# A change to a kernel

A Trainium2 kernel in raw Bass. Each change is traced through the code before it is run; then its result is given, and at the end why.

## The inputs

From the reference program:

~~~python
D_MODEL = 1024
BATCH = 1
SEQ = 512
DEPTH = 1
CHUNK = 64
MIX_WIDTH = D_MODEL
HEAD_DIM = 64
CONV_WIDTH = MIX_WIDTH // 2
RWKV_WIDTH = MIX_WIDTH - CONV_WIDTH
CONV_GROUPS = CONV_WIDTH // HEAD_DIM
RWKV_HEADS = RWKV_WIDTH // HEAD_DIM
CONV_K = 3
DECAY_LORA = 64
AAA_LORA = 64
GATE_LORA = 128
N_EXPERTS = 32
TOP_K = 4
D_FF = D_MODEL
SWIGLU_LIMIT = 7.0
SWIGLU_ALPHA = 1.702
MOE_BLOCK = 128
NORM_EPS = 1e-5
GN_EPS = HEAD_DIM * 1e-5
CONV_COLS = 3 * CONV_WIDTH
RWKV_COLS = 3 * RWKV_WIDTH + DECAY_LORA + AAA_LORA + GATE_LORA
IN_COLS = CONV_COLS + RWKV_COLS
kernel_name = "hymba_conv_rwkv7_moe_encoder"
_drawn_inputs = setup_inputs
def setup_inputs(seed: int = 0) -> dict:
    key = jax.random.key(seed)
    ks = jax.random.split(key, 26)
    f32 = jnp.float32
    L = DEPTH
    def nrm(k, shape, scale):
        return jax.random.normal(k, shape, f32) * scale
    def gain(k, shape):
        return 1.0 + 0.02 * jax.random.normal(k, shape, f32)
    return {
        "x": nrm(ks[0], (BATCH, SEQ, D_MODEL), 1.0),
        "w_in": nrm(ks[1], (L, D_MODEL, IN_COLS), D_MODEL ** -0.5),
        "conv_w": nrm(ks[2], (L, CONV_K, CONV_WIDTH), CONV_K ** -0.5),
        "conv_norm_g": gain(ks[3], (L, CONV_WIDTH)),
        "rwkv_mu": jax.random.uniform(ks[4], (L, RWKV_COLS), f32, 0.0, 1.0),
        "w0": jax.random.uniform(ks[5], (L, RWKV_WIDTH), f32, -6.0, 0.0),
        "w_up": nrm(ks[6], (L, DECAY_LORA, RWKV_WIDTH), 0.5 * DECAY_LORA ** -0.5),
        "a0": nrm(ks[7], (L, RWKV_WIDTH), 0.5),
        "a_up": nrm(ks[8], (L, AAA_LORA, RWKV_WIDTH), 0.5 * AAA_LORA ** -0.5),
        "g_up": nrm(ks[9], (L, GATE_LORA, RWKV_WIDTH), GATE_LORA ** -0.5),
        "k_k": 0.85 + 0.05 * jax.random.normal(ks[10], (L, RWKV_WIDTH), f32),
        "k_a": 1.0 + 0.05 * jax.random.normal(ks[11], (L, RWKV_WIDTH), f32),
        "r_k": nrm(ks[12], (L, RWKV_HEADS, HEAD_DIM), 0.1),
        "gn_w": gain(ks[13], (L, RWKV_WIDTH)),
        "gn_b": nrm(ks[14], (L, RWKV_WIDTH), 0.01),
        "w_out": nrm(ks[15], (L, MIX_WIDTH, D_MODEL), MIX_WIDTH ** -0.5),
        "norm_mix_g": gain(ks[16], (L, D_MODEL)),
        "norm_ffn_g": gain(ks[17], (L, D_MODEL)),
        "w_router": nrm(ks[18], (L, D_MODEL, N_EXPERTS), D_MODEL ** -0.5),
        "b_router": nrm(ks[19], (L, N_EXPERTS), 0.01),
        "w_gu": nrm(ks[20], (L, N_EXPERTS, D_MODEL, 2 * D_FF), D_MODEL ** -0.5),
        "b_gu": nrm(ks[21], (L, N_EXPERTS, 2 * D_FF), 0.01),
        "w_down": nrm(ks[22], (L, N_EXPERTS, D_FF, D_MODEL), D_FF ** -0.5),
        "b_down": nrm(ks[23], (L, N_EXPERTS, D_MODEL), 0.01),
        "norm_final_g": gain(ks[24], (D_MODEL,)),
    }
def setup_inputs(seed=0):
    import zlib
    import numpy as np
    out = dict(_drawn_inputs(seed))
    spreads = {}
    factors = {'gn_b': 3.642, 'b_gu': 8.0, 'b_down': 8.0, 'norm_final_g': 2.855}
    for name, (base, spread) in spreads.items():
        noise = np.random.default_rng([zlib.crc32(name.encode()), seed]).standard_normal(out[name].shape)
        drawn = base * np.exp(spread * noise) if base else spread * noise
        out[name] = __import__('jax').numpy.asarray(drawn.astype(out[name].dtype))
    for name, factor in factors.items():
        out[name] = (out[name] * factor).astype(out[name].dtype)
    return out
~~~

## The kernel

This version passes the check below. Parts that the changes do not touch are left out, as marked.

~~~python
import concourse.bass as bass
from concourse import mybir
from contextlib import ExitStack
F32 = mybir.dt.float32
BF16 = mybir.dt.bfloat16
I32 = mybir.dt.int32
ALU = mybir.AluOpType
ACT = mybir.ActivationFunctionType
AX = mybir.AxisListType
P = 128
D = 1024
KD = D // P
T = 512
NT = T // P
NJ = 4
C = 64
NCH = T // C
NCP = NCH // 2
# ... lines 19 to 26 left out
NQ = 26
GQ = 2
NG = NQ // GQ
Q_R, Q_K, Q_V, Q_WA, Q_G, Q_U, Q_B, Q_C = 0, 4, 8, 12, 13, 14, 18, 22
PC_GMIX, PC_GFFN, PC_CW, PC_CG, PC_MU = 0, 8, 16, 28, 32
# ... lines 32 to 38 stand in the diff
FAR = 1.0e6
def build(nc, x, w_in, pcol, consts, iota, wa_up, g_up, w_out, w_router, b_router,
          w_gu, b_gu, w_down, b_down, g_final, out):
    h2_dram = nc.dram_tensor("h2_scratch", (T, D), F32, kind="Internal").ap()
    y_dram = nc.dram_tensor("y_scratch", (T * TOPK, D), F32, kind="Internal").ap()
    ctx = ExitStack()
    with ctx:
        def sb(name, shape, dt=F32):
            return ctx.enter_context(nc.sbuf_tensor(name, shape, dt))
        def sem(name):
            return ctx.enter_context(nc.semaphore(name))
        ring = sb("weight_ring", [P, 24 * 1024])
# ... lines 51 to 53 left out
        mats = sb("tables", [P, M_N, P])
        pc = sb("channel_params", [P, PC_N])
        small = sb("small", [P, 64])
        psum = ctx.enter_context(nc.psum_tensor("psum", [P, 8 * 512], F32))
        def bank(b, lo=0, hi=512):
            return psum[:, b * 512 + lo:b * 512 + hi]
        ident = mats[:, M_ID, :]
        head_ones = mats[:, M_HEAD, :]
        ones = mats[:, M_ONE, :]
        eps_c = small[:, 0:1]
        gneps_c = small[:, 1:2]
# ... lines 65 to 69 left out
        oT = hT[:, 0:4, :]
        tmpo = hT[:, 4:8, :]
        pT = area[:, 8192:8192 + NQ * T].rearrange("p (q t) -> p q t", q=NQ)
# ... lines 73 to 84 left out
        LL, QB, MT, QK, TI, UI, XI, LB = (mat(n) for n in range(8))
        def row(n):
            return ring[:, n * 512:(n + 1) * 512]
        atm, btm, ktm, vtm, mv, u0, wt, sa = (row(n) for n in range(8))
# ... lines 89 to 94 stand in the diff
        pend = small[:, 8:8 + NJ * NCH].rearrange("p (j c) -> p j c", j=NJ)
        wout_sb = wdn_sb
        xr = area[:, 0:4096].rearrange("p (a n) -> p a n", a=NT)
        h2T = area[:, 4096:8192].rearrange("p (k t) -> p k t", k=KD)
# ... lines 99 to 116 left out
        iot = sb("iota_tables", [P, 512])
# ... lines 118 to 137 left out
        row1, row0 = (sb(f"row_of_y{n}", [P, 1], I32) for n in (1, 0))
        rowc = sb("row_now", [P, 1], I32)
        ints = sb("block_ints", [P, 96], I32)
# ... lines 141 to 173 stand in the diff
        dn_used = [sem(f"w_down_used{k}") for k in range(KD - 1)]
        (s_sel, s_idx, s_row, s_bsel, s_cur, s_gath, s_scat, s_xt, s_xti, s_dn, s_y) = (sem(n) for n in (
            "slots_selected", "slot_index_out", "slot_rows_ready", "bias_selected", "slot_data_current",
            "gathered", "scattered", "x_transposed", "xinT_ready", "down_done", "y_ready"))
        s_gm, s_sg, s_at, s_ate = ([sem(f"{n}{h}") for h in range(2)] for n in (
            "gate_min_ready", "sigmoid_ready", "act_transposed", "actT_ready"))
        pool_turns = sem("pool_turns")
        s_gu = [sem(f"gate_up_done{h}") for h in range(2)]
        s_act = [sem(f"act_ready{h}") for h in range(2)]
        fills = {}
        per_bank = [0] * 8
# ... lines 185 to 196 stand in the diff
            for at_g, kinds in ((LORA_AT, ("w", "a")), (NORM_AT, ("kk", "bonus"))):
                for kind in kinds if g == at_g else ():
                    for j in range(NJ):
                        plan((kind, j), 4 + j)
            for q in range(g * GQ, (g + 1) * GQ):
                plan(("p", q), q % 4)
        for cp in range(NCP):
            for n in range(4):
                plan(("tm", cp, n), n)
            for name, b in (("L1", 4), ("LT", 6), ("MT", 0), ("QB", 2), ("QK", 4)):
                for par in range(2):
                    plan((name, cp, par), b + par)
            if cp > 0:
                plan(("mean", cp - 1), 0)
            for lev in range(NLEV):
                for par in range(2):
                    plan(("X", cp, lev, par), 6 + par)
                for par in range(2):
# ... lines 215 to 220 stand in the diff
            plan(("o", cp), 4)
            for c in (2 * cp, 2 * cp + 1):
# ... lines 223 to 237 stand in the diff
                for n in range(2):
                    plan(("x2", a, n), X2_BANK[a] + n)
            if a > 1:
                for m in after_x2(a):
                    for n in range(2):
                        plan(("h2T", m, n), H2_BANK[m] + n)
                    plan(("lgT", m), H2_BANK[m])
        for b, name in ((6, "lg"), (7, "rank"), (0, "cnt")):
            plan((name,), b)
        def fill(name):
            b, n = fills[name]
            if n > 1:
                nc.tensor.wait_ge(free[b], n - 1)
            return b
        def filled(eng, name):
            b, n = fills[name]
            eng.wait_ge(full[b], n)
            return b
# ... lines 256 to 259 left out
        block = ctx.enter_context(nc.Block())
        @block.sync
        def _(sp):
# ... lines 263 to 269 stand in the diff
                b = g % 4
                if g >= 4:
                    sp.wait_ge(w_used[b], g // 4)
# ... lines 273 to 278 stand in the diff
                sp.dma_start(xr[:, a, :], xv[:, a, :]).then_inc(ld_xr, 16)
            sp.wait_ge(o_ready, NCP)
            sp.wait_ge(conv_done, NJ)
            for n in range(3):
                sp.dma_start(bstage[n * E:(n + 1) * E, 0:2 * FF], b_gu).then_inc(ld_bias, 16)
                sp.dma_start(bstage[n * E:(n + 1) * E, 2 * FF:2 * FF + D], b_down).then_inc(ld_bias, 16)
            sp.dma_start(wr_sb, w_router.rearrange("(k p) e -> p k e", p=P)).then_inc(ld_wr, 16)
# ... lines 286 to 289 left out
            for k in range(KD):
                if k == 6:
                    sp.wait_ge(bias_ready, 1)
                sp.dma_start(wgu_sb[:, k, :], gu_rows(0, k)).then_inc(gu_in[k], 16)
            for a in range(NT):
                sp.wait_ge(h2_ready, a + 1)
                sp.dma_start(h2_dram[a * P:(a + 1) * P, :], h2[:, a, :]).then_inc(h2_stored, 16)
            for k in range(KD):
                sp.dma_start(wdn_sb[:, k, :], down_rows(0, k)).then_inc(dn_in[k], 16)
            def expert_weights(i, e):
                for k in range(KD):
                    sp.wait_ge(gu_used[k], i)
                    sp.dma_start(wgu_sb[:, k, :], gu_rows(e, k)).then_inc(gu_in[k], 16)
                for k in range(KD):
                    if k < KD - 1:
                        sp.wait_ge(dn_used[k], i)
                    else:
                        sp.wait_ge(s_dn, i + 1)
                    sp.dma_start(wdn_sb[:, k, :], down_rows(e, k)).then_inc(dn_in[k], 16)
            with sp.Fori(1, E) as i:
                expert_weights(i, i)
            sp.wait_ge(routed, 1)
# ... lines 312 to 316 left out
            sp.wait_ge(h2_stored, 16 * NT)
            sp.dma_start(gfin, g_final.to_broadcast((P, D))).then_inc(ld_gf, 16)
            sp.wait_ge(moe_done, 1)
            yv = y_dram.rearrange("(a p k) n -> p a (k n)", p=P, k=TOPK)
            for a in range(NT):
                sp.dma_start(ring[:, a * 4096:(a + 1) * 4096], yv[:, a, :]).then_inc(ld_y[a], 16)
            ov = out.rearrange("(a p) n -> p a n", p=P)
            for a in range(NT):
                sp.wait_ge(fin_ready, a + 1)
                sp.dma_start(ov[:, a, :], xr[:, a, :]).then_inc(out_stored, 16)
            sp.wait_ge(out_stored, 16 * NT)
        @block.gpsimd
        def _(pool):
# ... lines 330 to 334 left out
            pool.drain().then_inc(init_done, 1)
            def conv(j):
# ... lines 337 to 350 left out
                pool.tensor_tensor(z, u, u, ALU.mult).then_inc(conv_y, 1)
            def conv_norm(j):
                pool.wait_ge(conv_inv, j + 1)
# ... lines 354 to 358 left out
                pool.drain().then_inc(conv_done, 1)
            pool.wait_ge(ld_par, 96)
            pool.wait_ge(p_ready, NQ)
            pool.wait_ge(cm_ready, 1)
            for cp in range(NCP):
                for lev in range(NLEV):
                    if lev == 0:
                        pool.wait_ge(l_ready, cp + 1)
                    else:
                        filled(pool, ("X", cp, lev - 1, 1))
                    m = mats[:, M_LEV + lev:M_LEV + lev + 1, :].to_broadcast((P, NH, P))
                    pool.tensor_tensor(LB, LL, m, ALU.mult).then_inc(lb_ready, 1)
                    if lev < 2 and 2 * cp + lev < NCH - 1:
                        c = 2 * cp + lev
                        if c >= 2:
                            pool.wait_ge(st_ready, c - 1)
                        pool.tensor_tensor(pcm[c % 2], head_ones.rearrange("p (o v) -> p o v", o=1).to_broadcast((P, NJ, P)),
                                           pend[:, :, c:c + 1].to_broadcast((P, NJ, P)), ALU.mult).then_inc(pcm_ready, 1)
# ... lines 377 to 384 stand in the diff
                rows = slice(n * E, (n + 1) * E)
                pool.drain()
                pool.tensor_copy(bparts[rows, :], bstage[rows, :])
# ... lines 388 to 394 left out
            last.then_inc(bias_ready, 1)
            def small(i):
                return pool.value_load(ints[0:1, bass.ds(i + 32, 1)], min_val=0, max_val=1)
            def gather(halves):
                src = h2_dram.rearrange("t (f n) -> (t f) n", f=2) if halves else h2_dram
                pool.indirect_dma_start(xg[:, 0:D // 2] if halves else xg, None, src,
                                        bass.IndirectOffsetOnAxis(ap=rown[:, 0:1], axis=0),
                                        bounds_check=src.shape[0] - 1, oob_is_err=False).then_inc(s_gath, 16)
            def scatter(halves):
                dst = y_dram.rearrange("t (f n) -> (t f) n", f=2) if halves else y_dram
                pool.indirect_dma_start(dst, bass.IndirectOffsetOnAxis(ap=rowc[:, 0:1], axis=0),
                                        yb[:, 0:D // 2] if halves else yb, None,
                                        bounds_check=dst.shape[0] - 1, oob_is_err=False).then_inc(s_scat, 16)
# ... lines 408 to 421 left out
            pool.wait_ge(h2_stored, 16 * NT)
            pool.wait_ge(routed, 1)
# ... lines 424 to 446 left out
        def _(act):
# ... lines 448 to 451 left out
            for a in range(NT):
# ... lines 453 to 455 left out
                nc.scalar.activation(rs[:, a:a + 1], ssq[:, a:a + 1], ACT.Sqrt, scale=1.0 / D,
                                     bias=eps_c).then_inc(root_done, 1)
            act.wait_ge(ld_par, 96)
            for k in range(1, KD, 2):
                b = filled(act, ("hT", k))
                nc.scalar.activation(hT[:, k, :], bank(b), ACT.Copy, scale=col(PC_GMIX + k)).then_inc(free[b], 1)
            def evacuate_p(q):
                b = filled(act, ("p", q))
                nc.scalar.activation(pT[:, q, :], bank(b), ACT.Copy).then_inc(free[b], 1)
                act.drain().then_inc(p_ready, 1)
            act.wait_ge(root_done, NT)
            for q in range(Q_G + 2):
                evacuate_p(q)
            act.wait_ge(q_ready, 14)
            nc.scalar.activation(pT[0:64, Q_WA, :], pT[0:64, Q_WA, :], ACT.Tanh)
            nc.scalar.activation(pT[:, Q_G, :], pT[:, Q_G, :], ACT.Sigmoid).then_inc(lora_in, 1)
            for q in range(Q_G + 2, GQ * LORA_AT):
                evacuate_p(q)
            for kind, dst, bias_at, done in (("w", ldec, PC_W0, sig_ready), ("a", bt, PC_A0, a_ready)):
                for j in range(NJ):
                    b = filled(act, (kind, j))
                    nc.scalar.activation(dst[:, j, :], bank(b), ACT.Sigmoid, bias=col(bias_at + j)).then_inc(free[b], 1)
                act.drain().then_inc(done, 1)
            act.wait_ge(kr_ready, 1)
            nc.scalar.activation(dbuf, at, ACT.Square).then_inc(kksq_ready, 1)
            for q in range(GQ * LORA_AT, GQ * NORM_AT):
                evacuate_p(q)
                if q == GQ * LORA_AT + 1:
                    act.wait_ge(cx_ready, 1)
                    nc.scalar.activation(ldec, ldec, ACT.Exp)
            for j in range(NJ):
                b = filled(act, ("kk", j))
                nc.scalar.activation(dbuf[:, j, :], bank(b), ACT.Sqrt).then_inc(free[b], 1)
            act.drain().then_inc(kkroot_ready, 1)
            act.wait_ge(kmod_ready, 1)
            nc.scalar.activation(e2, cdec, ACT.Exp, scale=-1.0)
            for q in range(GQ * NORM_AT, NQ):
                evacuate_p(q)
                if q == NQ - 3:
                    act.wait_ge(e1_free, 1)
                    nc.scalar.activation(dbuf, cdec, ACT.Exp).then_inc(e_ready, 1)
            def cols3(t, cp):
                return t[:, :, cp * P:(cp + 1) * P]
            def bank3(b):
                return bank(b).rearrange("p (j t) -> p j t", j=NJ)
            def scan_squares(cp):
                act.wait_ge(centred, cp + 1)
# ... lines 503 to 509 stand in the diff
                    b = filled(act, ("tm", cp, n))
                    nc.scalar.activation(dst, bank(b), ACT.Copy).then_inc(free[b], 1)
                act.drain().then_inc(tm_ready, 2)
                for par in range(2):
                    b = filled(act, ("L1", cp, par))
                    nc.scalar.activation(LL[:, par * 4:par * 4 + 4, :], bank3(b), ACT.Copy).then_inc(free[b], 1)
                act.drain().then_inc(l_ready, 1)
                for lev in range(NLEV):
                    for par in range(2):
                        b = filled(act, ("X", cp, lev, par))
                        nc.scalar.activation(XI[:, par * 4:par * 4 + 4, :], bank3(b), ACT.Copy).then_inc(free[b], 1)
                        act.drain().then_inc(x_ready, 1)
                    if cp > 0 and lev == 0:
# ... lines 523 to 535 stand in the diff
                act.drain().then_inc(o_ready, 1)
            scan_squares(last_cp)
            scan_root(last_cp)
            for a in range(NT):
                act.wait_ge(x2_ready, a + 1)
                nc.scalar.activation(h2[:, a, :], xr[:, a, :], ACT.Square, accum_out=ssq[:, a:a + 1])
                act.drain()
                nc.scalar.activation(rs[:, a:a + 1], ssq[:, a:a + 1], ACT.Sqrt, scale=1.0 / D,
                                     bias=eps_c).then_inc(root2_done, 1)
            act.wait_ge(shift_ready, 1)
            nc.scalar.activation(gate, t_b, ACT.Exp).then_inc(exp_ready, 1)
# ... lines 547 to 550 left out
            def act_block(i):
                small = act.value_load(ints[0:1, bass.ds(i + 32, 1)], min_val=0, max_val=1)
                with act.If(small > 0):
                    sigmoid(i, 0).then_inc(s_sg[0], 1)
                    act.wait_ge(s_at[0], i + 1)
                    nc.scalar.activation(actT.rearrange("p (f k) s -> p k f s", f=2)[:, :, :, 0:HALF],
                                         bank(0).rearrange("p (k f s) -> p k f s", f=2, s=HALF),
                                         ACT.Copy).then_inc(s_ate[0], 1)
# ... lines 559 to 563 left out
                    nc.scalar.activation(yb[:, 0:512], bank(4), ACT.Copy, scale=gcur).then_inc(s_y, 1)
                with act.Else():
                    for h in range(2):
                        sigmoid(i, h).then_inc(s_sg[h], 1)
                    for h in range(2):
                        act.wait_ge(s_at[h], i + 1)
                        nc.scalar.activation(actT[:, 4 * h:4 * h + 4, :], bank(2 * h).rearrange("p (k s) -> p k s", k=4),
                                             ACT.Copy).then_inc(s_ate[h], 1)
# ... lines 572 to 574 left out
                    nc.scalar.activation(yb, psum[:, 4 * 512:6 * 512], ACT.Copy, scale=gcur).then_inc(s_y, 1)
            act.wait_ge(routed, 1)
# ... lines 577 to 582 left out
            for a in range(NT):
# ... lines 584 to 587 left out
                nc.scalar.activation(rs[:, a:a + 1], ssq[:, a:a + 1], ACT.Sqrt, scale=1.0 / D,
                                     bias=eps_c).then_inc(root3_done, 1)
        @block.vector
        def _(dve):
            def col(n):
                return pc[:, n:n + 1]
            def tt(out, a, b, op):
                return nc.vector.tensor_tensor(out, a, b, op)
# ... lines 596 to 628 left out
            dve.drain().then_inc(kr_ready, 1)
            dve.wait_ge(sig_ready, 1)
            ts(ldec, ldec, DECAY_SCALE, None, ALU.mult)
            dve.drain()
            dve.wait_ge(ld_mask, 16)
# ... lines 634 to 636 left out
            tt(ldec, cdec, ldec, ALU.subtract).then_inc(cx_ready, 1)
            dve.wait_ge(a_ready, 1)
# ... lines 639 to 644 left out
            dve.drain().then_inc(kmod_ready, 1)
            for j in range(NJ):
                stt(bonus[:, j, :], pT[:, Q_R + j, :], col(PC_RK + j), pT[:, Q_K + j, :], ALU.mult, ALU.mult)
            dve.drain().then_inc(rk_ready, 1)
            dve.wait_ge(kkroot_ready, 1)
# ... lines 650 to 654 left out
            dve.drain().then_inc(e1_free, 1)
            stt(bt, at, -1.0, bt, ALU.mult, ALU.mult)
            for j in range(NJ):
                b = filled(dve, ("bonus", j))
                tt(bonus[:, j, :], bank(b), pT[:, Q_V + j, :], ALU.mult).then_inc(free[b], 1)
# ... lines 660 to 667 left out
            def cols3(t, cp):
                return t[:, :, cp * P:(cp + 1) * P]
            def bank3(b):
                return bank(b).rearrange("p (j t) -> p j t", j=NJ)
            def per_channel(n):
                return pc[:, n:n + NJ].rearrange("p (j o) -> p j o", o=1).to_broadcast((P, NJ, P))
            def scan_centre(cp):
                b = filled(dve, ("mean", cp))
# ... lines 676 to 687 stand in the diff
                tt(o, o, per_channel(PC_GNW), ALU.mult)
                dve.drain()
                tt(o, o, per_channel(PC_GNB), ALU.add)
                dve.drain()
                tt(o, o, cols3(bonus, cp), ALU.add)
                dve.drain()
                b = filled(dve, ("g", cp))
                tt(cols3(pT[:, Q_R:Q_R + NJ, :], cp), bank3(b), o, ALU.mult).then_inc(free[b], 1)
# ... lines 696 to 703 left out
            for cp in range(NCP):
                for n, dst in ((0, atm), (1, btm)):
                    b = filled(dve, ("tm", cp, n))
                    nc.vector.tensor_copy(dst, bank(b)).then_inc(free[b], 1)
                dve.drain().then_inc(tm_ready, 2)
                for par in range(2):
                    b = filled(dve, ("LT", cp, par))
                    masked(UI[:, par * 4:par * 4 + 4, :], b, M_L1UP).then_inc(free[b], 1)
                dve.drain()
                tt(UI, UI, ident8, ALU.add)
                dve.drain().then_inc(u_ready, 2)
                transposed(slice(0, NH))
                dve.drain().then_inc(t_ready, 2)
                for name, dst, m in (("MT", MT, M_STRICT), ("QB", QB, M_INCL), ("QK", QK, M_INCL)):
                    for par in range(2):
                        b = filled(dve, (name, cp, par))
                        masked(dst[:, par * 4:par * 4 + 4, :], b, m).then_inc(free[b], 1)
                dve.drain().then_inc(m_ready, 1)
                if cp > 0:
                    scan_centre(cp - 1)
                for lev in range(NLEV):
                    for par in range(2):
                        hs = slice(par * 4, par * 4 + 4)
                        b = filled(dve, ("U", cp, lev, par))
                        tt(UI[:, hs, :], UI[:, hs, :], bank3(b), ALU.add).then_inc(free[b], 1)
                        dve.drain().then_inc(u_ready, 1)
                    if lev < NLEV - 1:
# ... lines 731 to 736 stand in the diff
                    rows = slice((c % 2) * C, (c % 2) * C + C)
                    b = filled(dve, ("sa", c))
                    dve.wait_ge(u0_ready, cp + 1)
                    tt(sa[rows, :], psum[rows, b * 512:(b + 1) * 512], u0[rows, :], ALU.add).then_inc(free[b], 1)
# ... lines 741 to 743 left out
                    b = filled(dve, ("st", c))
                    tt(tmp_state, bank(b).rearrange("p (j v) -> p j v", j=NJ), state[c % 3], ALU.add).then_inc(free[b], 1)
                    dve.drain()
                    dve.wait_ge(pcm_ready, c + 1)
                    tt(state[(c + 1) % 3], tmp_state, pcm[c % 2], ALU.mult)
# ... lines 749 to 758 stand in the diff
            dve.wait_ge(ld_par, 96)
            def residual(a):
                for n in range(2):
                    b = filled(dve, ("x2", a, n))
                    xs = xr[:, a, n * 512:(n + 1) * 512]
                    tt(xs, xs, bank(b), ALU.add).then_inc(free[b], 1)
                dve.drain().then_inc(x2_ready, 1)
            def second_norm(a):
                dve.wait_ge(root2_done, a + 1)
                nc.vector.reciprocal(rs[:, a:a + 1], rs[:, a:a + 1])
                dve.drain()
                ts(h2[:, a, :], xr[:, a, :], rs[:, a:a + 1], None, ALU.mult).then_inc(h2_ready, 1)
            def h2_gain(a):
                for n in range(2):
                    b = filled(dve, ("h2T", a, n))
                    tt(h2T[:, 4 * n:4 * n + 4, a * P:(a + 1) * P], bank3(b),
                       pc[:, PC_GFFN + 4 * n:PC_GFFN + 4 * n + 4].rearrange("p (k o) -> p k o", o=1)
                       .to_broadcast((P, 4, P)), ALU.mult).then_inc(free[b], 1)
                dve.drain().then_inc(h2T_ready, 1)
            def logits_bias(a):
                b = filled(dve, ("lgT", a))
                ts(lgts[:, a * P:(a + 1) * P], psum[0:E, b * 512:b * 512 + P], brt, None, ALU.add).then_inc(free[b], 1)
                dve.drain().then_inc(lgT_ready, 1)
# ... lines 782 to 797 left out
            nc.vector.tensor_copy(lg, bank(b, 0, NS).rearrange("p (a e) -> p a e", a=NT)).then_inc(free[b], 1)
# ... lines 799 to 805 left out
            tt(t_b, lg, v8[:, :, 0:1].to_broadcast((P, NT, E)), ALU.subtract).then_inc(shift_ready, 1)
# ... lines 807 to 1001 left out
            def final_norm(a):
                dve.wait_ge(root3_done, a + 1)
                nc.vector.reciprocal(rs[:, a:a + 1], rs[:, a:a + 1])
                dve.drain()
                stt(xr[:, a, :], xr[:, a, :], rs[:, a:a + 1], gfin, ALU.mult, ALU.mult).then_inc(fin_ready, 1)
            dve.wait_ge(ld_gf, 16)
            for a in range(NT):
# ... lines 1009 to 1016 left out
                tt(xs, xs, yr[0], ALU.add).then_inc(sum_ready, 1)
# ... lines 1018 to 1021 left out
        def _(pe):
            mm = nc.tensor.matmul
            pe.sem_inc(s_dn, 1)
            pe.wait_ge(ld_par, 96)
            for a in range(NT):
                pe.wait_ge(h_ready, a + 1)
                for k in range(KD):
                    last = nc.tensor.transpose(bank(k, a * P, (a + 1) * P), xa[:, a, k * P:(k + 1) * P], ident)
                    if a == NT - 1:
                        last.then_inc(full[fill(("hT", k))], 1)
            for b in range(KD):
                pe.wait_ge(free[b], 1)
# ... lines 1034 to 1042 stand in the diff
                    last = mm(bank(b, j * P, (j + 1) * P), wup[:, 1, j * P:(j + 1) * P],
                              pT[:, Q_G, cp * P:(cp + 1) * P], start=True, stop=True)
                last.then_inc(full[b], 1)
            for g in range(NG):
                if g == LORA_AT:
                    pe.wait_ge(lora_in, 1)
                    for kind, rows in (("w", slice(0, 64)), ("a", slice(64, 128))):
                        for j in range(NJ):
                            b = fill((kind, j))
                            mm(bank(b), wup[rows, 0, j * P:(j + 1) * P], pT[rows, Q_WA, :], start=True,
                               stop=True).then_inc(full[b], 1)
                if g == NORM_AT:
                    pe.wait_ge(kksq_ready, 1)
                    for j in range(NJ):
                        head_sums("kk", j, dbuf[:, j, :])
                    pe.wait_ge(rk_ready, 1)
                    for j in range(NJ):
                        head_sums("bonus", j, bonus[:, j, :])
                pe.wait_ge(ld_w[g % 4], 16 * (g // 4 + 1))
                for q in range(g * GQ, (g + 1) * GQ):
                    b = fill(("p", q))
                    m0 = (q - g * GQ) * P
                    for k in range(KD):
                        last = mm(bank(b), wbuf[g % 4][:, k, m0:m0 + P], hT[:, k, :], start=(k == 0), stop=(k == KD - 1))
# ... lines 1067 to 1072 stand in the diff
            for cp in range(NCP):
                cols = slice(cp * P, (cp + 1) * P)
                for n, src in enumerate((at, bt, kt_, v_)):
                    b = fill(("tm", cp, n))
                    for j in range(NJ):
                        last = nc.tensor.transpose(bank(b, j * P, (j + 1) * P), src[:, j, cols], ident)
                    last.then_inc(full[b], 1)
                for name, left, right in (("L1", at, bt), ("LT", bt, at), ("MT", kt_, at), ("QB", bt, rt_),
                                          ("QK", kt_, rt_)):
                    for par in range(2):
                        b = fill((name, cp, par))
                        ch = slice(par * 64, par * 64 + 64)
                        for j in range(NJ):
                            last = mm(bank(b, j * P, (j + 1) * P), left[ch, j, cols], right[ch, j, cols],
# ... lines 1087 to 1093 stand in the diff
                        pe.wait_ge(u_ready, cp * 2 * (NLEV + 1) + 2 * lev + (2 if lev == 0 else par + 1))
                        b = fill(("X", cp, lev, par))
                        for j in range(NJ):
                            s = par * 4 + j
                            last = mm(bank(b, j * P, (j + 1) * P), LB[:, s, :], UI[:, s, :], start=True, stop=True)
                        last.then_inc(full[b], 1)
                    for par in range(2):
                        pe.wait_ge(t_ready, cp * 2 * NLEV + 2 * lev + (2 if lev == 0 else par + 1))
                        pe.wait_ge(x_ready, 2 * (cp * NLEV + lev) + par + 1)
                        b = fill(("U", cp, lev, par))
                        for j in range(NJ):
                            s = par * 4 + j
# ... lines 1106 to 1113 stand in the diff
                for h in range(NH):
                    last = mm(bank(b, h * 64, h * 64 + 64), MT[:, slot(h), :], vtm[:, h * 64:h * 64 + 64],
                              start=True, stop=True)
                last.then_inc(full[b], 1)
                pe.wait_ge(u_ready, (cp + 1) * 2 * (NLEV + 1))
                b = fill(("wt", cp))
# ... lines 1120 to 1122 left out
                last.then_inc(full[b], 1)
# ... lines 1124 to 1128 left out
                last.then_inc(full[b], 1)
                pe.wait_ge(wt_ready, cp + 1)
                o_bank = fill(("o", cp))
                def out_of_state(c):
                    for j in range(NJ):
                        off = o_bank * 512 + j * P + (c % 2) * C
                        mm(psum[:, off:off + C], state[c % 3][:, j, :], rt_[:, j, c * C:(c + 1) * C],
                           start=False, stop=False, skip_group_check=True)
                def out_of_frames(left, right, start):
                    for h in range(NH):
                        last = mm(psum[(h % 2) * 64:(h % 2) * 64 + 64, o_bank * 512 + h // 2 * P:o_bank * 512 + h // 2 * P + P],
# ... lines 1140 to 1148 stand in the diff
                    if c > 0:
                        pe.wait_ge(st_ready, c)
                    b = fill(("sa", c))
                    for j in range(NJ):
                        last = mm(psum[rows, b * 512 + j * P:b * 512 + (j + 1) * P],
                                  wt[:, j * P + rc:j * P + rc + C], state[c % 3][:, j, :], start=True, stop=True)
                    last.then_inc(full[b], 1)
# ... lines 1156 to 1164 stand in the diff
                    b = fill(("st", c))
                    for j in range(NJ):
                        js = slice(j * P, (j + 1) * P)
                        mm(bank(b, j * P, (j + 1) * P), ktm[rows, js], vtm[rows, js], start=True, stop=False)
# ... lines 1169 to 1176 stand in the diff
            def project(a, n):
                b = fill(("x2", a, n))
                for k in range(KD):
                    last = mm(bank(b), y_tiles[k][:, a * P:(a + 1) * P], wout_sb[:, k, n * 512:(n + 1) * 512],
# ... lines 1181 to 1195 stand in the diff
                    b = fill(("h2T", a, n))
                    for k in range(4):
                        kk = 4 * n + k
                        last = nc.tensor.transpose(bank(b, k * P, (k + 1) * P), h2[:, a, kk * P:(kk + 1) * P], ident)
                    last.then_inc(full[b], 1)
            def logits(a):
                pe.wait_ge(h2T_ready, a + 1)
# ... lines 1203 to 1206 left out
                last.then_inc(full[b], 1)
            pe.wait_ge(ld_wr, 16)
            for a in range(1, NT):
                if a == last_cp:
                    pe.wait_ge(y_ready, NCP)
# ... lines 1212 to 1216 left out
            pe.wait_ge(lgT_ready, NT)
# ... lines 1218 to 1221 left out
            last.then_inc(full[b], 1)
            pe.wait_ge(sel_ready, 1)
            for name, left, right in (("rank", mats[:, M_TRI, :], sel), ("cnt", ones, psel)):
                b = fill((name,))
                mm(bank(b, 0, NS), left, flat(right), start=True, stop=True).then_inc(full[b], 1)
# ... lines 1227 to 1343 left out
            pe.wait_ge(bias_ready, 1)
            pe.wait_ge(routed, 1)
# ... lines 1346 to 1362 left out
def tables():
# ... lines 1364 to 1366 left out
    m = np.zeros((P, M_N, P), np.float32)
# ... lines 1368 to 1370 left out
    m[:, M_INCL] = same & (s <= t)
    m[:, M_TRI] = s < t
    m[:, M_ONE] = 1
# ... lines 1374 to 1379 stand in the diff
    io[:, 192:224] = np.arange(E)
    io[:, 224:240] = np.arange(EXTRA)
    io[:, 240:244] = s + P * np.arange(NT)
# ... lines 1383 to 1389 left out
def kernel(x, w_in, conv_w, conv_norm_g, rwkv_mu, w0, w_up, a0, a_up, g_up, k_k, k_a, r_k, gn_w, gn_b, w_out,
# ... lines 1391 to 1396 left out
    mats, iota = tables()
# ... lines 1398 to 1424 left out
~~~

## The check

Each version is built for the chip and then run in the instruction-level simulator with its race detector on. The run must end, and the outputs must be finite and agree with the reference within bounds. A version can fail by a data race, a semaphore race, a deadlock, NaN or inf, wrong values, a read of memory that it has not written, or a refusal by the build. The simulator fills memory that was never written with NaN and refuses most reads of bytes that still belong to an earlier tile.

## Change 1, to the kernel above

~~~diff
--- before.py
+++ after.py
@@ -32,7 +32,9 @@
 PC_W0, PC_A0, PC_KK, PC_KA, PC_RK, PC_GNW, PC_GNB, PC_N = 46, 50, 54, 58, 62, 66, 70, 74
 (M_ID, M_HEAD, M_STRICT, M_INCL, M_TRI, M_ONE, M_L1UP, M_LEV) = 0, 1, 2, 3, 4, 5, 6, 7
 LEVELS = (2, 4, 8, 16, 32)
-M_N = M_LEV + len(LEVELS)
+M_PACK = M_LEV + len(LEVELS)
+M_SPREAD = M_PACK + 4
+M_N = M_SPREAD + 4
 EPS = 1e-5
 GN_EPS = 64 * 1e-5
 DECAY_SCALE = -0.6065306597126334
@@ -89,6 +91,8 @@
         state = [row(8 + n).rearrange("p (j v) -> p j v", j=NJ) for n in range(3)]
         pcm = [row(11 + n).rearrange("p (j v) -> p j v", j=NJ) for n in range(2)]
         conv_t = row(14)
+        conv_rms = row(14)
+        scan_rms = row(15)
         tmp_state = row(13).rearrange("p (j v) -> p j v", j=NJ)
         wup = sb("lora_up", [P, 2, T])
         rmask = e2[:, 0, :]
@@ -141,33 +145,35 @@
         bsel = sb("bias_selector", [3 * E, P], BF16)
         ld_x = [sem(f"x_loaded{a}") for a in range(NT)]
         ld_y = [sem(f"y_loaded{a}") for a in range(NT)]
-        (ld_par, ld_mask, ld_wout, ld_xr, ld_wr, ld_bias, ld_gf, out_stored) = (sem(n) for n in (
-            "params_loaded", "mask_loaded", "w_out_loaded", "x_reloaded", "w_router_loaded",
+        (ld_par, ld_mask, ld_pack, ld_wout, ld_xr, ld_wr, ld_bias, ld_gf, out_stored) = (sem(n) for n in (
+            "params_loaded", "mask_loaded", "head_tables_loaded", "w_out_loaded", "x_reloaded", "w_router_loaded",
             "bias_loaded", "g_final_loaded", "out_stored"))
         ld_w = [sem(f"w_in_loaded{b}") for b in range(4)]
         w_used = [sem(f"w_in_used{b}") for b in range(4)]
         full = [sem(f"bank_full{b}") for b in range(8)]
         free = [sem(f"bank_free{b}") for b in range(8)]
-        (init_done, sq_done, root_done, h_ready, hT_ready, p_ready, q_ready, lora_in, sig_ready, a_ready,
-         kr_ready, kksq_ready, kkroot_ready, rk_ready, bonus_done, c_ready, cx_ready, kmod_ready, e1_free,
+        (init_done, root_done, h_ready, hT_ready, p_ready, q_ready, lora_in, sig_ready, a_ready,
+         kr_ready, kksq_ready, kkroot_ready, rk_ready, cx_ready, kmod_ready, e1_free,
          e_ready, cm_ready) = (sem(n) for n in (
-            "tables_set", "squares_summed", "root_ready", "h_ready", "hT_ready", "projection_ready", "shifted_ready",
+            "tables_set", "root_ready", "h_ready", "hT_ready", "projection_ready", "shifted_ready",
             "lora_inputs_ready", "decay_sigmoid_ready", "rate_ready", "kr_ready", "kk_squares_ready",
-            "kk_root_ready", "bonus_products_ready", "bonus_done", "log_decay_ready", "log_decay_before_ready",
+            "kk_root_ready", "bonus_products_ready", "log_decay_before_ready",
             "k_modified", "e1_place_free", "decay_exps_ready", "tilde_ready"))
-        (conv_y, conv_root, conv_inv, conv_done, tm_ready, l_ready, m_ready, t_ready, u_ready, x_ready, lb_ready,
+        (conv_y, conv_root, conv_rec, conv_inv, gninv_ready, conv_done, tm_ready, l_ready, m_ready, t_ready,
+         u_ready, x_ready, lb_ready,
          mv_ready, u0_ready, wt_ready, sa_ready, st_ready, pcm_ready, o_ready, centred, gnsq_ready, gnroot_ready,
          y_ready) = (sem(n) for n in (
-            "conv_y", "conv_root", "conv_inverse", "conv_done", "time_major_ready", "L_ready", "MQ_ready",
+            "conv_y", "conv_root", "conv_inverse", "conv_inverse_spread", "gn_inverse_ready", "conv_done",
+            "time_major_ready", "L_ready", "MQ_ready",
             "T_ready", "U_ready", "X_ready", "level_ready", "mv_ready", "u0_ready", "wt_ready", "sa_ready",
             "state_ready", "chunk_decay_ready", "scan_output_ready", "centred", "gn_squares_ready",
             "gn_root_ready", "mixer_ready"))
-        (x2_ready, sq2_done, root2_done, h2_ready, h2_stored, h2T_ready, lgT_ready, lg_ready, shift_ready,
-         exp_ready, sel_ready, routed, bias_ready, sum_ready, sq3_done, root3_done, fin_ready, moe_done) = (
+        (x2_ready, root2_done, h2_ready, h2_stored, h2T_ready, lgT_ready, shift_ready,
+         exp_ready, sel_ready, routed, bias_ready, sum_ready, root3_done, fin_ready, moe_done) = (
             sem(n) for n in (
-            "x2_ready", "squares2_summed", "root2_ready", "h2_ready", "h2_stored", "h2T_ready", "logitsT_ready",
-            "logits_ready", "gate_shift_ready", "gate_exps_ready", "selection_ready", "routed", "bias_ready",
-            "sum_ready", "squares3_summed", "root3_ready", "final_ready", "experts_done"))
+            "x2_ready", "root2_ready", "h2_ready", "h2_stored", "h2T_ready", "logitsT_ready",
+            "gate_shift_ready", "gate_exps_ready", "selection_ready", "routed", "bias_ready",
+            "sum_ready", "root3_ready", "final_ready", "experts_done"))
         gu_in = [sem(f"w_gu_in{k}") for k in range(KD)]
         gu_used = [sem(f"w_gu_used{k}") for k in range(KD)]
         dn_in = [sem(f"w_down_in{k}") for k in range(KD)]
@@ -185,12 +191,14 @@
         def plan(name, b):
             per_bank[b] += 1
             fills[name] = (b, per_bank[b])
+        CONV_SUM_AT = 2
         LORA_AT, NORM_AT = 8, 10
         NLEV = len(LEVELS)
         for k in range(KD):
             plan(("hT", k), k)
-        def conv_sums_in(cp):
-            return (2 * cp - 2, 2 * cp - 1) if cp in (1, 2) else ()
+        CONV_SPREAD = {1: (0, 1), 2: (2, 3)}
+        def conv_spread(cp, lev):
+            return CONV_SPREAD.get(lev, ()) if cp == NCP - 1 else ()
         def after_x2(a):
             return {2: (0,), 3: (1, 2, 3)}.get(a, ())
         for g in range(NG):
@@ -215,6 +223,10 @@
                     plan(("U", cp, lev, par), 2 + par)
                 if cp > 0 and lev == 0:
                     plan(("var", cp - 1), 5)
+                if cp > 0 and lev == 3:
+                    plan(("spread", cp - 1), 0)
+                for j in conv_spread(cp, lev):
+                    plan(("conv_spread", j), 4 + j % 2)
             plan(("mv", cp), 4)
             plan(("u0", cp), 5)
             plan(("wt", cp), 6)
@@ -223,15 +235,15 @@
                 plan(("sa", c), 7)
                 if c < NCH - 1:
                     plan(("st", c), c % 2)
-            for j in conv_sums_in(cp):
-                plan(("conv", j), 6)
+            if cp == CONV_SUM_AT:
+                plan(("conv",), 6)
             if cp > 0:
                 plan(("g", cp - 1), 5)
         last_cp = NCP - 1
         X2_BANK = {0: 6, 1: 0, 2: 2, 3: 6}
         H2_BANK = {0: 4, 1: 0, 2: 4, 3: 2}
         for name, b in ((("mean", last_cp), 4), (("x2", 0, 0), 6), (("var", last_cp), 5), (("x2", 0, 1), 7),
-                        (("g", last_cp), 4)):
+                        (("g", last_cp), 4), (("spread", last_cp), 5)):
             plan(name, b)
         for a in range(NT):
             if a > 0:
@@ -263,7 +275,7 @@
             xv = x.rearrange("(a p) n -> p a n", p=P)
             for a in range(NT):
                 sp.dma_start(xa[:, a, :], xv[:, a, :]).then_inc(ld_x[a], 16)
-            for dst, src in ((mats[:, :, :], consts), (pc[:, :], pcol), (iot[:, :], iota[:, 0:512]),
+            for dst, src in ((mats[:, 0:M_PACK, :], consts[:, 0:M_PACK, :]), (pc[:, :], pcol), (iot[:, :], iota[:, 0:512]),
                              (wup[:, 0, :], wa_up), (wup[:, 1, :], g_up), (brt, b_router)):
                 sp.dma_start(dst, src).then_inc(ld_par, 16)
             for g in range(NG):
@@ -273,6 +285,7 @@
                 sp.dma_start(wbuf[b], w_in[g]).then_inc(ld_w[b], 16)
                 if g == 3:
                     sp.dma_start(rmask, iota[:, 512:1024]).then_inc(ld_mask, 16)
+                    sp.dma_start(mats[:, M_PACK:M_N, :], consts[:, M_PACK:M_N, :]).then_inc(ld_pack, 16)
                     sp.dma_start(wout_sb, w_out.rearrange("(k p) n -> p k n", p=P)).then_inc(ld_wout, 16)
             sp.wait_ge(m_ready, NCP)
             for a in range(NT):
@@ -377,8 +390,8 @@
                 if cp < 2:
                     for j in (2 * cp, 2 * cp + 1):
                         conv(j)
-                if cp >= 2:
-                    for j in conv_sums_in(cp - 1):
+                if cp == NCP - 1:
+                    for j in range(NJ):
                         conv_norm(j)
             pool.wait_ge(ld_bias, 96)
             for n in range(3):
@@ -503,7 +516,8 @@
                 nc.scalar.activation(cols3(tmpo, cp), cols3(oT, cp), ACT.Square).then_inc(gnsq_ready, 1)
             def scan_root(cp):
                 b = filled(act, ("var", cp))
-                nc.scalar.activation(cols3(tmpo, cp), bank3(b), ACT.Sqrt, scale=1.0 / 64, bias=gneps_c).then_inc(free[b], 1)
+                nc.scalar.activation(scan_rms[:, cp * P:(cp + 1) * P], bank(b, 0, P), ACT.Sqrt, scale=1.0 / 64,
+                                     bias=gneps_c).then_inc(free[b], 1)
                 act.drain().then_inc(gnroot_ready, 1)
             for cp in range(NCP):
                 for n, dst in ((2, ktm), (3, vtm)):
@@ -523,13 +537,17 @@
                         scan_squares(cp - 1)
                     if cp > 0 and lev == 1:
                         scan_root(cp - 1)
+                    for j in conv_spread(cp, lev):
+                        b = filled(act, ("conv_spread", j))
+                        nc.scalar.activation(pT[:, Q_C + j, :], bank(b), ACT.Copy).then_inc(free[b], 1)
+                        act.drain().then_inc(conv_inv, 1)
                 for name, dst, done in (("mv", mv, mv_ready), ("wt", wt, wt_ready), ("u0", u0, u0_ready)):
                     b = filled(act, (name, cp))
                     nc.scalar.activation(dst, bank(b), ACT.Copy).then_inc(free[b], 1)
                     act.drain().then_inc(done, 1)
-                for j in conv_sums_in(cp):
-                    b = filled(act, ("conv", j))
-                    nc.scalar.activation(pT[:, Q_C + j, :], bank(b), ACT.Sqrt, scale=1.0 / 64, bias=eps_c).then_inc(free[b], 1)
+                if cp == CONV_SUM_AT:
+                    b = filled(act, ("conv",))
+                    nc.scalar.activation(conv_rms, bank(b), ACT.Sqrt, scale=1.0 / 64, bias=eps_c).then_inc(free[b], 1)
                     act.drain().then_inc(conv_root, 1)
                 b = filled(act, ("o", cp))
                 nc.scalar.activation(cols3(oT, cp), bank3(b), ACT.Copy).then_inc(free[b], 1)
@@ -676,12 +694,14 @@
                 dve.wait_ge(o_ready, cp + 1)
                 stt(cols3(oT, cp), bank3(b), -1.0 / 64, cols3(oT, cp), ALU.mult, ALU.add).then_inc(free[b], 1)
                 dve.drain().then_inc(centred, 1)
+            def scan_inverse(cp):
+                dve.wait_ge(gnroot_ready, cp + 1)
+                z = scan_rms[:, cp * P:(cp + 1) * P]
+                nc.vector.reciprocal(z, z)
+                dve.drain().then_inc(gninv_ready, 1)
             def scan_unit(cp):
-                o, d = cols3(oT, cp), cols3(tmpo, cp)
-                dve.wait_ge(gnroot_ready, cp + 1)
-                nc.vector.reciprocal(d, d)
-                dve.drain()
-                tt(o, o, d, ALU.mult)
+                b = filled(dve, ("spread", cp))
+                tt(cols3(oT, cp), cols3(oT, cp), bank3(b), ALU.mult).then_inc(free[b], 1)
                 dve.drain()
             def scan_gate(cp):
                 o = cols3(oT, cp)
@@ -731,6 +751,8 @@
                         for par in range(2):
                             transposed(slice(par * 4, par * 4 + 4))
                             dve.drain().then_inc(t_ready, 1)
+                    if cp > 0 and lev == 2:
+                        scan_inverse(cp - 1)
                 if cp > 0:
                     scan_unit(cp - 1)
                 for c in (2 * cp, 2 * cp + 1):
@@ -749,10 +771,12 @@
                     dve.drain().then_inc(st_ready, 1)
                 if cp > 0:
                     scan_gate(cp - 1)
-                for j in conv_sums_in(cp):
-                    dve.wait_ge(conv_root, j + 1)
-                    nc.vector.reciprocal(pT[:, Q_C + j, :], pT[:, Q_C + j, :]).then_inc(conv_inv, 1)
+                if cp == CONV_SUM_AT:
+                    dve.wait_ge(conv_root, 1)
+                    nc.vector.reciprocal(conv_rms, conv_rms)
+                    dve.drain().then_inc(conv_rec, 1)
             scan_centre(last_cp)
+            scan_inverse(last_cp)
             scan_unit(last_cp)
             scan_gate(last_cp)
             dve.wait_ge(ld_xr, 16 * NT)
@@ -1034,9 +1058,24 @@
             def head_sums(kind, j, src):
                 b = fill((kind, j))
                 mm(bank(b), head_ones, src, start=True, stop=True).then_inc(full[b], 1)
-            def scan_sums(kind, cp, src):
-                b = fill((kind, cp))
-                mm(bank(b), head_ones, src[:, :, cp * P:(cp + 1) * P], start=True, stop=True).then_inc(full[b], 1)
+            def scan_mean(cp):
+                b = fill(("mean", cp))
+                mm(bank(b), head_ones, oT[:, :, cp * P:(cp + 1) * P], start=True, stop=True).then_inc(full[b], 1)
+            def packed_sums(out, src):
+                for j in range(NJ):
+                    last = mm(out, mats[:, M_PACK + j, :], src(j), start=(j == 0), stop=(j == NJ - 1))
+                return last
+            def scan_squares_sum(cp):
+                pe.wait_ge(gnsq_ready, cp + 1)
+                b = fill(("var", cp))
+                packed_sums(bank(b, 0, P), lambda j: tmpo[:, j, cp * P:(cp + 1) * P]).then_inc(full[b], 1)
+            def scan_spread(cp):
+                pe.wait_ge(gninv_ready, cp + 1)
+                b = fill(("spread", cp))
+                for j in range(NJ):
+                    last = mm(bank(b, j * P, (j + 1) * P), mats[:, M_SPREAD + j, :], scan_rms[:, cp * P:(cp + 1) * P],
+                              start=True, stop=True)
+                last.then_inc(full[b], 1)
             def gate_product(cp):
                 b = fill(("g", cp))
                 for j in range(NJ):
@@ -1067,6 +1106,7 @@
                     if q % GQ == GQ - 1:
                         pe.drain().then_inc(w_used[g % 4], 1)
                     last.then_inc(full[b], 1)
+            pe.wait_ge(ld_pack, 16)
             rt_, kt_, v_ = pT[:, Q_R:Q_R + 4, :], pT[:, Q_K:Q_K + 4, :], pT[:, Q_V:Q_V + 4, :]
             pe.wait_ge(cm_ready, 1)
             pe.wait_ge(init_done, 2)
@@ -1087,7 +1127,7 @@
                                       start=True, stop=True)
                         last.then_inc(full[b], 1)
                 if cp > 0:
-                    scan_sums("mean", cp - 1, oT)
+                    scan_mean(cp - 1)
                 for lev in range(NLEV):
                     pe.wait_ge(lb_ready, cp * NLEV + lev + 1)
                     for par in range(2):
@@ -1106,8 +1146,13 @@
                             last = mm(bank(b, j * P, (j + 1) * P), TI[:, s, :], XI[:, s, :], start=True, stop=True)
                         last.then_inc(full[b], 1)
                     if cp > 0 and lev == 0:
-                        pe.wait_ge(gnsq_ready, cp)
-                        scan_sums("var", cp - 1, tmpo)
+                        scan_squares_sum(cp - 1)
+                    if cp > 0 and lev == 3:
+                        scan_spread(cp - 1)
+                    for j in conv_spread(cp, lev):
+                        pe.wait_ge(conv_rec, 1)
+                        b = fill(("conv_spread", j))
+                        mm(bank(b), mats[:, M_SPREAD + j, :], conv_rms, start=True, stop=True).then_inc(full[b], 1)
                 pe.wait_ge(m_ready, cp + 1)
                 pe.wait_ge(tm_ready, 4 * cp + 4)
                 b = fill(("mv", cp))
@@ -1140,9 +1185,6 @@
                                   left[:, h * 64:h * 64 + 64], right[:, slot(h), :], start=start and h < 2, stop=not start,
                                   skip_group_check=True)
                     return last
-                def conv_sum(j):
-                    pe.wait_ge(conv_y, j + 1)
-                    head_sums("conv", j, pT[:, Q_C + j, :])
                 for c in (2 * cp, 2 * cp + 1):
                     rc = (c % 2) * C
                     rows = slice(rc, rc + C)
@@ -1156,9 +1198,6 @@
                     if c == 2 * cp:
                         out_of_frames(vtm, QK, True)
                     out_of_state(c)
-                    if c > 2 * cp:
-                        for j in conv_sums_in(cp)[1:]:
-                            conv_sum(j)
                     pe.wait_ge(sa_ready, c + 1)
                     if c == NCH - 1:
                         break
@@ -1169,8 +1208,10 @@
                         last = mm(bank(b, j * P, (j + 1) * P), btm[rows, js], sa[rows, js], start=False, stop=True)
                     last.then_inc(full[b], 1)
                     if c == 2 * cp:
-                        for j in conv_sums_in(cp)[:1]:
-                            conv_sum(j)
+                        if cp == CONV_SUM_AT:
+                            pe.wait_ge(conv_y, NJ)
+                            b = fill(("conv",))
+                            packed_sums(bank(b), lambda j: pT[:, Q_C + j, :]).then_inc(full[b], 1)
                         if cp > 0:
                             gate_product(cp - 1)
                 out_of_frames(sa, QB, False).then_inc(full[o_bank], 1)
@@ -1181,15 +1222,15 @@
                               start=(k == 0), stop=(k == KD - 1))
                 last.then_inc(full[b], 1)
             pe.wait_ge(o_ready, NCP)
-            scan_sums("mean", last_cp, oT)
+            scan_mean(last_cp)
             pe.wait_ge(ld_wout, 16)
             pe.wait_ge(conv_done, NJ)
             pe.wait_ge(y_ready, last_cp)
             project(0, 0)
-            pe.wait_ge(gnsq_ready, NCP)
-            scan_sums("var", last_cp, tmpo)
+            scan_squares_sum(last_cp)
             project(0, 1)
             gate_product(last_cp)
+            scan_spread(last_cp)
             def transpose_h2(a):
                 pe.wait_ge(h2_ready, a + 1)
                 for n in range(2):
@@ -1374,6 +1415,9 @@
     m[:, M_L1UP] = (s // 2 == t // 2) & (s < t)
     for n, b in enumerate(LEVELS):
         m[:, M_LEV + n] = (s // (2 * b) == t // (2 * b)) & (s % (2 * b) >= b) & (t % (2 * b) < b)
+    for j in range(4):
+        m[:, M_PACK + j] = t // 16 == 2 * j + s // 64
+        m[:, M_SPREAD + j] = s == 16 * (2 * j + t // 64)
     io = np.zeros((P, 1024), np.float32)
     io[:, 0:64] = np.arange(1, 65)
     io[:, 64:192] = np.arange(1, P + 1)
~~~

### Trace

1. The diff, hunk by hunk.
- Constants: M_PACK=12, M_SPREAD=16, M_N 12 to 20.
- Views: `conv_rms = row(14)` (shared with `conv_t`), `scan_rms = row(15)`, both in `ring`.
- Semaphores: adds `ld_pack`, `conv_rec`, `gninv_ready`; drops six.
- Plan: `("conv",)` bank 6 at cp 2; `("spread", cp-1)` bank 0 at lev 3; `("conv_spread", j)` banks 4/5 at cp 3, lev 1 and 2; tail spread bank 5.
- SP: tables split into 0:12 (`ld_par`) and 12:20 (`ld_pack`).
- Pool: all `conv_norm` at cp 3.
- ACT: `scan_root` writes `scan_rms`; conv root writes `conv_rms`; spread copies go to `pT[:, Q_C + j]`.
- DVE: `scan_inverse`, `scan_unit` reading PSUM, one conv reciprocal.
- PE: packed sums and spreads. Host: new tables.

2. Do the unpackings agree? The first tuple has 18 names and 18 strings, the second 24 and 24, the third 15 and 15, the load tuple 9 and 9. `ld_par` still gets six DMAs, 96. No printed line uses a dropped semaphore; the omitted lines cannot be checked.

3. Is the table algebra right? `mm` gives lhsT.T @ rhs. With `t // 16 == 2 * j + s // 64`, output row t sums the 64 channels of head t//16. Each row gets a nonzero term from one j, and start at j=0 with stop at j=3 adds the rest as zeros. `s == 16 * (2 * j + t // 64)` returns row 16h to channel t of block j, the head 2j+t//64. All 128 rows are written, so Sqrt and reciprocal see no unwritten data. The values match the old per-channel ones.

4. Are the new tables loaded before use? The second DMA increments `ld_pack` by 16, and PE runs `pe.wait_ge(ld_pack, 16)` before the scan. Pool masks are rows 7 to 11, inside the first DMA. Closed.

5. Does bank order match PE order? Bank 0 at cp=1: tm, MT, mean(0), spread(0) at lev 3, st(2). PE issues the same order. Bank 5 at cp=3: tm does not use it; L1, QK, var(2), conv_spread 1, conv_spread 3, u0, g(2). PE: `scan_squares_sum` at lev 0, spreads at lev 1 and 2, then u0 and `gate_product`. Bank 4: L1, QK, conv_spread 0 and 2, mv, o. Bank 6 at cp=2: wt then conv. Tail: bank 4 mean, g; bank 5 var, spread. Every new fill has one free increment: `scan_unit`, the ACT copies, `scan_root`, the conv root.

6. Is there a wait cycle? At cp=1, ACT raises `gnsq_ready` after X lev 0, PE sums, ACT roots at lev 1, DVE inverts after lev 2, and PE spreads after U of lev 3, waiting `gninv_ready` >= 1. DVE reaches `scan_unit` after lev 4. At cp=2, PE waits `conv_y` >= 4; Pool issues conv(3) after the cp=1 levels and needs nothing later. DVE sets `conv_rec` at the end of cp 2; PE needs it at cp 3 lev 1. In the tail `gate_product` precedes `scan_spread`, and DVE takes spread, then g. No cycle appears.

7. Is row 14 safe? Pool's `conv_t` use in conv(0..3) ends before `conv_y` reaches 4 as far as printed (the body is partly left out), and ACT writes `conv_rms` after that sum. The last read of `conv_rms` is the lev 2 spread matmul at cp 3. Even if the omitted `conv_norm` lines use `conv_t`, Pool gets there only after `filled(pool, ("X", cp, lev - 1, 1))` with lev=4, a PE matmul of lev 3, later in PE order. Matmuls complete in program order, says the Trainium skill's TensorE page. SP's reuse of the ring waits for `conv_done`, which follows. Row 14 holds.

8. Is row 15 safe at the start? It lies at ring columns 7680:8192, under the fourth w_in buffer if those fill the first 8192 columns. ACT first writes it at cp=1, after every projection was evacuated. Across cp, column slices are disjoint.

9. Is row 15 safe at the end? The tail is `scan_root(last_cp)`, `scan_inverse(last_cp)`, `scan_spread(last_cp)`, all after ACT's last `o_ready`. ACT writes ring[7680+384:8192], DVE inverts it in place, PE reads it. SP at the same time has passed `sp.wait_ge(o_ready, NCP)` and `sp.wait_ge(conv_done, NJ)`, issues seven small DMAs, then runs
`sp.dma_start(wgu_sb[:, k, :], gu_rows(0, k))` for k=0,1,... with only `if k == 6: sp.wait_ge(bias_ready, 1)`.

Where does `wgu_sb` lie? Its definition is left out. The ring has 24*1024 float columns; gate/up needs 8*2048=16384 and down needs 8*1024=8192, exactly the ring. `wout_sb = wdn_sb` is loaded at g == 3 and must survive the scan, which occupies rows 0 to 15, so `wdn_sb` cannot be the first 8192 columns. Gate/up then covers the first 16384, and slice k=3 is columns 6144:8192, rows 12 to 15. The k == 6 guard fits a bias stage in the upper part of the same region.

10. Does anything order slice k=3 with the tail? Before the change the tail used `oT`, `tmpo`, PSUM and pT, so `o_ready` = 4 freed every ring row. Now it needs three more hops: mean, centring, squares, sum, root, inverse, spread. SP waits on neither `gnroot_ready`, `gninv_ready` nor `y_ready` in any printed line. Lines 286 to 289 are not visible; `gu_rows` and `down_rows` are used right after and defined nowhere printed, so those four lines could be just these two helpers. `conv_done` is raised by Pool after level work of cp 3 and says nothing of the last GroupNorm. The DMA write of row 15 is therefore unordered with ACT's write, DVE's read and write, and PE's read.

11. Remaining places. Growth of `tables` is 4096 bytes per partition; the total cannot be formed. `scan_unit` has one PSUM input and one SBUF input, legal. `tmpo` is only overwritten per slice. Copy into `Q_C + j` follows the packed conv sum through `conv_root`, `conv_rec` and the spread.

12. Weighing: banks, counts, tables and order of waits hold. The one fault is `scan_rms` in row 15 outliving `o_ready` = 4, while the expert 0 gate/up load reuses those bytes. It is missing order on any schedule, so the race detector should report it before wrong values matter. Doubt remains over the omitted definition of `wgu_sb` and lines 286 to 289. The forecast is a data race in SBUF.

Verdict before the run: it fails with a data race (chance of passing: 12 in 100).

### Result

The version failed with a data race.

~~~text
RaceCondition: Single-core race (core 0)
WRITE(weight_ring) without proper synchronization with prior op WRITE(weight_ring) that updates w_gu_in3 to 16, but this WRITE only waited on w_gu_in3 >= 0. The prior op is SDMA packets on HWDGE queue of SP (qSPDynamicHW) engines 0,1,2,3,4,5,6,7,8,9,10,11,12,13,14,15 (#40 on engine 0).
Prior Instruction I-104 :  SP DMACopy out=[dt.float32@weight_ring_set+6144:[[24576, 128], [1, 2048]]] in=[dt.float32@in_w_gu_set+786432:[[2048, 128], [1, 2048]]] queue=qSPDynamicHW mode=Copy oob_is_err=True cce_op=AluOpType.bypass single_packet=False ant_dge_precooked=True  update:S[w_gu_in3]+=16
Current Instruction I-1177 : ACT Activation wait:S[bank_full5]>=26 out=[dt.float32@weight_ring_set+8064:[[24576, 128], [1, 128]]] in=[dt.float32@psum_set+2560:[[4096, 128], [1, 128]], dt.float32@small_set+1:[[64, 128], [1, 1]], 0.015625, 0] func=ActivationFunctionType.Sqrt  update:S[bank_free5]++1
~~~

## Trying a fix

Steps 9 and 10 found it: I-104, updating `w_gu_in3`, writes ring columns 6144 to 8191; I-1177, `scan_root(last_cp)`, writes `scan_rms` from 8064, unordered. SP must wait for the last spread before slice 3; `y_ready` at `NCP` likely follows it. `conv_done` already covers `conv_rms`.

~~~diff
--- before.py
+++ after.py
@@ -302,4 +302,6 @@
                 return w_down[bass.ds(e * FF + k * P, P), :]
             for k in range(KD):
+                if k == 3:
+                    sp.wait_ge(y_ready, NCP)
                 if k == 6:
                     sp.wait_ge(bias_ready, 1)
~~~

The spread matmuls fill bank 5 after the root and the inverse, `scan_unit` waits for that fill, and `scan_gate` follows, so `y_ready` at 4 orders every use of row 15 before slice 3. The tail needs no gate/up weights, and `w_out` and the bias loads are issued earlier, so no wait cycle appears. The increment of `y_ready` stands on a left-out line, and a later fault may have been hidden; both risks look small. Chance of passing: 88 in 100.

The patched version passed the check.

The race is gone, and the check passed with `y_ready` at `NCP` waited before slice 3. The order is real, so the patch cures the fault; that `y_ready` follows the last spread rested on a left-out line. The patched version was not run on a chip. It gives up the overlap of slices 3 to 7 with the last GroupNorm. Another place, untested, is `scan_rms = tmpo[:, 0, :]`, which leaves the ring if `hT`, whose definition is left out, lies outside it.

## Why change 1 failed

The deciding rule is that a DMA and an engine that touch the same bytes, at least one of them writing, need a chain of semaphore waits or explicit drains between them. The Trainium skill's architecture page calls unsynchronised concurrent access to one memory a real hazard. Before the change `scan_root` wrote `tmpo`, in `hT`, so `o_ready` at 4 was late enough for the refill.

A chip has the same missing order: roots could overwrite expert 0 weights, or weights replace the roots, depending on timing.

The trace in hindsight. The trace's forecast was right. Steps 9 and 10 decided it.

Step 10 miscounts: "three more hops: mean, centring, squares, sum, root, inverse, spread" lists seven; the three that touch row 15 are root, inverse and spread.

The place of `wgu_sb` in step 9 was inferred from a left-out definition; the message's 6144 with 24576 per partition confirms it for k=3. Step 10 guessed that lines 286 to 289 hold no wait; the result shows none there that orders this pair. Step 8's placing of the w_in buffers and step 7's view of `conv_t` rested on left-out lines. The patched version passed with row 15 kept, so only its tail needed mending.

To carry over. When a temporary moves into a buffer that a later DMA refills, find its last use, here the peeled tail after the loop, and check that at least one of the refill's waits (here `o_ready` and `conv_done`) counts an event that follows that use.
